# A change to a kernel

A Trainium2 kernel in raw Bass. Each change is traced through the code before it is run; then its result is given, and at the end why.

## The inputs

From the reference program:

~~~python
D_MODEL = 1024
BATCH = 1
SEQ = 256
DEPTH = 2
HEAD_DIM = 64
A_HEADS = D_MODEL // (4 * HEAD_DIM)
A_VDIM = 2 * HEAD_DIM
B_HEADS = D_MODEL // (2 * HEAD_DIM)
C_HEADS = D_MODEL // HEAD_DIM
Q_BLOCK = 128
N_GROUPS = 4
EXPERTS_PER_GROUP = 4
N_EXPERTS = N_GROUPS * EXPERTS_PER_GROUP
TOP_K = 2
D_EXPERT = D_MODEL
MOE_BLOCK = 128
EPS = 1e-6
N_EVEN = (DEPTH + 1) // 2
N_ODD = DEPTH // 2
kernel_name = 'hybrid_diff_stickbreak_fox_hmoe'
_drawn_inputs = setup_inputs
def setup_inputs(seed: int = 0) -> dict:
    key = jax.random.key(seed)
    ks = iter(jax.random.split(key, 32))
    nrm = lambda shape, scale: jax.random.normal(next(ks), shape, jnp.float32) * scale
    gain = lambda shape: 1.0 + nrm(shape, 0.02)
    d = D_MODEL
    return {
        'x': nrm((BATCH, SEQ, d), 1.0),
        'norm_mix_g': gain((DEPTH, d)),
        'norm_ffn_g': gain((DEPTH, d)),
        'ab_w_in': nrm((N_EVEN, d, 3 * d), d ** -0.5),
        'a_q_gain': gain((N_EVEN, HEAD_DIM)),
        'a_k_gain': gain((N_EVEN, HEAD_DIM)),
        'a_lam_q1': nrm((N_EVEN, HEAD_DIM), 0.1),
        'a_lam_k1': nrm((N_EVEN, HEAD_DIM), 0.1),
        'a_lam_q2': nrm((N_EVEN, HEAD_DIM), 0.1),
        'a_lam_k2': nrm((N_EVEN, HEAD_DIM), 0.1),
        'a_subln_g': gain((N_EVEN, A_VDIM)),
        'ab_w_out': nrm((N_EVEN, d, d), d ** -0.5),
        'c_w_in': nrm((N_ODD, d, 3 * d + C_HEADS), d ** -0.5),
        'c_b_f': jax.random.uniform(next(ks), (N_ODD, C_HEADS), jnp.float32, 2.0, 5.0),
        'c_q_gain': gain((N_ODD, HEAD_DIM)),
        'c_k_gain': gain((N_ODD, HEAD_DIM)),
        'c_w_out': nrm((N_ODD, d, d), d ** -0.5),
        'moe_w_group': nrm((DEPTH, d, N_GROUPS), d ** -0.5),
        'moe_b_group': nrm((DEPTH, N_GROUPS), 0.01),
        'moe_w_router': nrm((DEPTH, d, N_EXPERTS), d ** -0.5),
        'moe_b_router': nrm((DEPTH, N_EXPERTS), 0.01),
        'moe_w_gate': nrm((DEPTH, N_EXPERTS, d, D_EXPERT), d ** -0.5),
        'moe_w_up': nrm((DEPTH, N_EXPERTS, d, D_EXPERT), d ** -0.5),
        'moe_w_down': nrm((DEPTH, N_EXPERTS, D_EXPERT, d), D_EXPERT ** -0.5),
    }
def setup_inputs(seed=0):
    import zlib
    import numpy as np
    out = dict(_drawn_inputs(seed))
    spreads = {}
    factors = {'a_lam_k2': 3.506,
     'c_q_gain': 8.0,
     'c_k_gain': 5.213,
     'moe_b_group': 4.358,
     'moe_b_router': 5.781}
    for name, (base, spread) in spreads.items():
        noise = np.random.default_rng([zlib.crc32(name.encode()), seed]).standard_normal(out[name].shape)
        drawn = base * np.exp(spread * noise) if base else spread * noise
        out[name] = __import__('jax').numpy.asarray(drawn.astype(out[name].dtype))
    for name, factor in factors.items():
        out[name] = (out[name] * factor).astype(out[name].dtype)
    return out
~~~

## The kernel

This version passes the check below. Parts that the changes do not touch are left out, as marked.

~~~python
import math
from contextlib import ExitStack
import concourse.bass as bass
from concourse import mybir
F32 = mybir.dt.float32
F32R = mybir.dt.float32r
BF16 = mybir.dt.bfloat16
I32 = mybir.dt.int32
ALU = mybir.AluOpType
ACT = mybir.ActivationFunctionType
AX_X = mybir.AxisListType.X
P = 128
D = 1024
T = 256
# ... lines 15 to 18 left out
COLS = 512
UNITS = 6
UNIT = SUB * D
HD = 64
A_HEADS, B_HEADS, C_HEADS = 4, 8, 16
JOBS = 8
N_GROUPS, PER_GROUP = 4, 4
N_EXPERTS = N_GROUPS * PER_GROUP
# ... lines 27 to 30 left out
QUAD = 4
# ... lines 32 to 37 left out
SLOTS = 64
ROUNDS = T // SLOTS
EPS = 1e-6
NEG = -1e30
SW = 3 * P
LAYERS = 2
LAM_INIT = 0.8 - 0.6 * math.exp(-0.3 * 0)
STEPS = 2 * UNITS
SCALE = HD ** -0.5
ROOTS_EVEN = 5
# ... lines 48 to 55 stand in the diff
            return ctx.enter_context(nc.semaphore(f"{name}_{layer}"))
        self.rsq_in = shared["rsq_in"]
        self.rsq_guess = shared["rsq_guess"]
        self.hn_ready = shared["hn_ready"]
        self.w_high = shared["w_high"]
        self.w_low = shared["w_low"]
        self.out_psum = shared["out_psum"]
        self.x_mixed = shared["x_mixed"]
        self.ht_psum = shared["ht_psum"]
        self.ht_ready = shared["ht_ready"]
        self.proj_psum = shared["proj_psum"]
        self.proj_out = shared["proj_out"]
# ... lines 68 to 71 left out
        self.squared = sem("squared")
        self.sumsq_psum = sem("sumsq_psum")
        self.root_done = sem("root_done")
# ... lines 75 to 111 left out
def trunk(nc, x, norm_mix_g, norm_ffn_g, ab_w_in, a_q_gain, a_k_gain, a_lam_q1, a_lam_k1, a_lam_q2,
          a_lam_k2, a_subln_g, ab_w_out, c_w_in, c_b_f, c_q_gain, c_k_gain, c_w_out, moe_w_group,
          moe_b_group, moe_w_router, moe_b_router, moe_w_gate, moe_w_up, moe_w_down, out):
    with ExitStack() as ctx:
# ... lines 116 to 151 left out
        squares = [pT_flat[:, COLS * i:COLS * (i + 1)] for i in range(2)]
# ... lines 153 to 171 left out
        slide = sb("slide", [P, 126])
# ... lines 173 to 181 left out
        lam_in = probs_flat[:, SW:SW + 4 * HD].rearrange("p (a b) -> p a b", a=4)
        lam_prod = probs_flat[:, SW + 4 * HD:SW + 6 * HD].rearrange("p (a b) -> p a b", a=2)
        lam_s = sb("lam_s", [P, 4])
# ... lines 185 to 192 left out
        root_y = sb("root_y", [P, T])
        root_t = root_ln
# ... lines 195 to 198 left out
        root_parts = probs_flat[0:96, 5 * T:5 * T + T // 2].bitcast(BF16)
# ... lines 200 to 218 left out
        take = root_y[:, P:P + NT * SLOTS].rearrange("p (t s) -> p t s", t=NT)
# ... lines 220 to 222 left out
        bank = [ctx.enter_context(nc.psum_tensor(f"bank{i}", [P, COLS], F32)) for i in range(8)]
        ACC, GATE, UP, Y, MISC = bank[0:4], bank[4], bank[5], bank[6], bank[7]
        O_BANK, SUM_BANK = bank[6], bank[7]
# ... lines 226 to 238 left out
        lam_sums = sem("lam_sums")
        lam_exp = sem("lam_exp")
# ... lines 241 to 253 left out
        shared = {name: sem(name) for name in (
            "rsq_in", "rsq_guess", "hn_ready", "w_high", "w_low",
            "out_psum", "x_mixed", "ht_psum", "ht_ready",
            "proj_psum", "proj_out", "o_psum", "o_ready", "scores_psum", "exp_done")}
# ... lines 258 to 265 left out
        norm_steps = [sum(2 for k, _ in units if k == "norm") for units in PLAN]
        SUBLN, SUB_AT = 4, JOBS - 2
        def is_b(layer, job):
            return layer == 0 and job >= A_HEADS
        def score_banks(layer, j):
            first = (2, 4, 0)[(j - A_HEADS) % 3] if is_b(layer, j) else 2 + 2 * (j % 2)
            return bank[first:first + 2]
# ... lines 273 to 282 left out
        def expert_rhs(u, s, half):
            return ring[u][:, s * D + HALF * half:s * D + HALF * (half + 1)]
        def maps_before(layer, job):
            return job + max(0, job - A_HEADS) if layer == 0 else 2 * job
        def roots_before(layer, which):
            names = ("mix", "qk") + (("sub",) if layer == 0 else ()) + ("ffn0", "ffn1")
            return names.index(which) + 1 + ROOTS_EVEN * layer
        def place(k, u):
            return PLACES[UNITS * k + u]
        def turns(quad, k):
            return quad * QUAD + k
        def used(s, quad, k, u):
            slot, lap = place(k, u)
# ... lines 296 to 302 stand in the diff
            return normed[:, t, HALF * h:HALF * (h + 1)].rearrange("p (q s) -> p s q", s=SUB)[:, s, :]
        def gains(table, layer, h, n):
            g = table[:, layer, SUB * h:SUB * (h + 1)]
            return g.rearrange("p (c a) -> p c a", a=1).to_broadcast([P, SUB, n])
        def on_diagonal(maps):
            return maps[:, 0:SW].rearrange("p (b k) -> p b k", b=3)[:, 0:3:2, :]
        def map_cols(i):
            return slice(0, P) if i == 0 else slice(P, SW)
        block = ctx.enter_context(nc.Block())
        @block.sync
        def _(sp):
# ... lines 314 to 339 left out
            for i, (q, k) in enumerate(((a_q_gain, a_k_gain), (c_q_gain, c_k_gain))):
                for j, g in enumerate((q, k)):
                    for m in range(2):
                        load(g_qk[HD * m:HD * (m + 1), i, j:j + 1],
# ... lines 344 to 364 left out
            for layer in range(LAYERS):
                s = layers[layer]
                for u in range(UNITS):
                    sp.wait_ge(s.proj_psum, STEPS * layer + 2 * u + 2)
# ... lines 369 to 371 left out
                sp.wait_ge(s.scores_psum, 2 * JOBS * (layer + 1))
                load_unit(layer, OVER_QK, OVER_QK - UNITS, 1)
                sp.wait_ge(s.o_ready, JOBS * layer + JOBS)
# ... lines 375 to 384 left out
                with sp.Fori(0, last_quad) as quad:
                    first = (quad & (N_EXPERTS // QUAD - 1)) * QUAD
                    next_first = ((quad + 1) & (N_EXPERTS // QUAD - 1)) * QUAD
                    for i in [*range(RING + 1, QUAD_UNITS), *range(RING + 1)]:
# ... lines 389 to 395 left out
                        load_unit(layer, slot, u, (first if i > RING else next_first) + k)
# ... lines 397 to 411 left out
        def _(pool):
            steps = [0]
            def own(ins):
                steps[0] += 1
                ins.then_inc(pool_step, 1)
                pool.wait_ge(pool_step, steps[0])
# ... lines 418 to 429 left out
            own(pool.memset(slide[:, :], 0.0))
            for g in range(3):
                made(pool.memset(slide[0:HD, 30 + 32 * g:31 + 32 * g], 1.0))
                made(pool.memset(slide[HD:P, 31 + 32 * g:32 + 32 * g], 1.0))
# ... lines 434 to 462 left out
        def _(act):
            act.preload_act_table_set("natural_log_exp_and_others")
            steps = [0]
            def own(ins):
                steps[0] += 1
                ins.then_inc(act_step, 1)
                act.wait_ge(act_step, steps[0])
# ... lines 470 to 472 left out
            def weights_high(layer, u):
                s = layers[layer]
                act.wait_ge(s.unit_loaded[u], WIN)
                if u >= 2:
                    act.wait_ge(s.proj_psum, STEPS * layer + 2 * (u - 1))
                for h in range(2):
                    part = slice(SUB * h, SUB * (h + 1))
                    act.activation(w_high[u % 2][:, part, :], win_view(u)[:, part, :],
                                   ACT.Copy).then_inc(s.w_high, 1)
            def root_guess(s, n, r, c0, c1, scale=1.0):
                act.wait_ge(s.rsq_in, n)
                own(act.activation(root_ln[0:r, c0:c1], root_x[0:r, c0:c1], ACT.Ln, scale=scale))
                act.activation(root_y[0:r, c0:c1], root_ln[0:r, c0:c1], ACT.Exp, scale=-0.5
                               ).then_inc(s.rsq_guess, 1)
            def slots_free(layer, j):
                s = layers[layer]
                if j >= 2 and is_b(layer, j - 2):
                    act.wait_ge(s.o_psum, JOBS * layer + j - 1)
                elif j >= 2:
                    act.wait_ge(s.t_psum, maps_before(layer, j - 1))
            def exponentials(layer, j):
                s = layers[layer]
                banks = score_banks(layer, j)
                if is_b(layer, j):
                    if j >= 2 and is_b(layer, j - 2):
                        act.wait_ge(s.t_psum, maps_before(layer, j - 1))
                    elif j >= 2:
                        act.wait_ge(s.o_psum, JOBS * layer + j - 1)
                    z = pT[:, 2 * (j % 2):2 * (j % 2) + 2, :]
                    for m in range(2):
                        act.wait_ge(s.scores_psum, 2 * JOBS * layer + 2 * j + m + 1)
                        last = act.activation(z[:, m, :], banks[m][:, 0:SW], ACT.Abs)
                    own(last)
                    own(act.activation(z, z, ACT.Exp, scale=-1.0))
                    act.activation(z, z, ACT.Ln, bias=1.0).then_inc(s.b_ln, 1)
                    return
                for m in range(2):
# ... lines 510 to 514 left out
                    for i in range(NT):
                        k = 2 * m + i
                        last = act.activation(probs[:, slot, map_cols(i)], b[:, map_cols(i)], ACT.Exp,
# ... lines 518 to 520 left out
            def second(layer, j):
                s = layers[layer]
                if is_b(layer, j):
                    slots_free(layer, j)
                    for m in range(2):
                        slot = 2 * (j % 2) + m
                        act.wait_ge(s.t_psum, maps_before(layer, j) + m + 1)
                        act.activation(probs[:, slot, :], score_banks(layer, j)[m][:, 0:SW], ACT.Exp
                                       ).then_inc(s.exp_done, 1)
                    return
                act.wait_ge(s.t_psum, maps_before(layer, j) + 1)
                if j >= 2:
                    act.wait_ge(s.o_psum, JOBS * layer + j - 1)
                act.activation(pT[:, 2 * (j % 2), :], bank[0][:, 0:SW], ACT.Copy).then_inc(s.pt_act, 1)
            def output(layer, j):
                s = layers[layer]
                act.wait_ge(s.o_psum, JOBS * layer + j + 1)
                act.activation(oT[:, j, :], O_BANK[:, 0:T], ACT.Copy).then_inc(s.o_ready, 1)
                if layer == 0 and j < A_HEADS:
                    act.wait_ge(s.o_ready, JOBS * layer + j + 1)
                    act.activation(o_squares[:, j, :], oT[:, j, :], ACT.Square
                                   ).then_inc(s.o_squared, 1)
            for layer in range(LAYERS):
# ... lines 544 to 549 left out
                    sum_squares(s, t)
                root_guess(s, roots_before(layer, "mix"), P, 0, NT)
                if not whole(layer, 0):
                    weights_high(layer, 0)
                act.wait_ge(s.ht_psum, 8 * layer + 4)
                act.wait_ge(s.ht_ready, 8 * layer + 4)
                for h in range(2):
                    part = slice(SUB * h, SUB * (h + 1))
                    act.activation(h_high[:, part, :], hT[:, part, :], ACT.Copy
                                   ).then_inc(tokens_high, 1)
# ... lines 560 to 565 stand in the diff
                        act.wait_ge(s.proj_out, STEPS * layer + j + 1)
                        if done >= 2:
                            act.wait_ge(s.sumsq_psum, done - 1)
                        c = first + 2 * (j % 2)
                        act.activation(squares[done % 2],
                                       qkT[:, c:c + 2, :].rearrange("p a b -> p (a b)"), ACT.Square
                                       ).then_inc(s.squared, 1)
                        done += 1
                    if j == 1 and layer == 1:
                        act.wait_ge(s.forget_abs, 1)
# ... lines 576 to 586 stand in the diff
                    if 1 <= i < JOBS + 1:
                        second(layer, i - 1)
                    if i >= 2:
                        output(layer, i - 2)
                    if layer == 0 and i == SUB_AT:
                        root_guess(s, roots_before(layer, "sub"), P, 0, T)
                for t in range(NT):
                    for h in range(2):
                        act.wait_ge(s.x_mixed, 4 * layer + 2 * t + h + 1)
                        act.activation(unread[2 * t + h],
# ... lines 597 to 599 left out
                    root_guess(s, roots_before(layer, f"ffn{t}"), P, t, t + 1, 1.0 / D)
                    if t == 1:
                        act.wait_ge(rt_shift, layer + 1)
                        act.activation(rt[:, 2], rt[:, 1], ACT.Exp).then_inc(rt_exp, 1)
# ... lines 604 to 608 left out
                act.activation(rt[:, 12, :, 1:2], rt[:, 12, :, 0:1], ACT.Exp).then_inc(rt_gap_exp, 1)
# ... lines 610 to 613 left out
                with act.Fori(0, last_quad + 1) as quad:
                    for k in range(QUAD):
                        now, after = turns(quad, k + 1), turns(quad, k + 2)
                        act.wait_ge(*used(s, quad, k, 1))
                        act.activation(sig, GATE[:, :], ACT.Exp, scale=-1.0).then_inc(s.gate_exp, 1)
# ... lines 619 to 622 left out
        def _(dve):
            steps = [0]
            def own(ins):
                steps[0] += 1
                ins.then_inc(dve_step, 1)
                dve.wait_ge(dve_step, steps[0])
            ts, tt, stt = nc.vector.tensor_scalar, nc.vector.tensor_tensor, nc.vector.scalar_tensor_tensor
            def root_in(s, src, r, c0, c1, count):
                ts(root_x[0:r, c0:c1], src, 1.0 / count, EPS, ALU.mult, ALU.add).then_inc(s.rsq_in, 1)
            def root_out(s, n, r, c0, c1):
                xs, ys, tmp = root_x[0:r, c0:c1], root_y[0:r, c0:c1], root_t[0:r, c0:c1]
                dve.wait_ge(s.rsq_guess, n)
                own(stt(tmp, xs, -0.5, ys, ALU.mult, ALU.mult))
                own(tt(tmp, tmp, ys, ALU.mult))
                return stt(ys, tmp, 1.5, ys, ALU.add, ALU.mult)
            def root(s, n, src, r, c0, c1, count):
                root_in(s, src, r, c0, c1, count)
                return root_out(s, n, r, c0, c1)
            def leave_transposed(layer, n, table, groups, first_bank):
                s = layers[layer]
                for g in groups:
                    t, h = g // 2, g % 2
                    dve.wait_ge(s.ht_psum, 8 * layer + 4 * n + g + 1)
                    tt(hT[:, SUB * h:SUB * (h + 1), P * t:P * (t + 1)],
                       bank[first_bank + g][:, :].rearrange("p (c t) -> p c t", c=SUB),
                       gains(table, layer, h, P), ALU.mult).then_inc(s.ht_ready, 1)
            def mix_norm(layer):
                s = layers[layer]
                dve.wait_ge(squares_summed, 3 * NT * layer + NT)
                own(root(s, roots_before(layer, "mix"), ssq[:, 0:NT], P, 0, NT, D))
                for t in range(NT):
                    ts(hn[:, t, :], x_sb[:, t, :], root_y[:, t:t + 1], None, ALU.mult
# ... lines 655 to 659 left out
            def mixed_and_normed(layer):
                s = layers[layer]
                def add(q):
                    dve.wait_ge(s.out_psum, 4 * layer + q + 1)
                    xq = x_sb[:, q // 2, HALF * (q % 2):HALF * (q % 2 + 1)]
                    tt(xq, bank[2 + q][:, :], xq, ALU.add).then_inc(s.x_mixed, 1)
                def norm(t):
                    xs, ys, tmp = root_x[:, t:t + 1], root_y[:, t:t + 1], root_t[:, t:t + 1]
# ... lines 668 to 670 left out
                    dve.wait_ge(s.rsq_guess, roots_before(layer, f"ffn{t}"))
                    own(stt(tmp, xs, -0.5 / D, ys, ALU.mult, ALU.mult))
                    own(tt(tmp, tmp, ys, ALU.mult))
# ... lines 674 to 683 left out
            def make_tables():
                dve.wait_ge(params_loaded, PARAMS)
                dve.wait_ge(consts_made, CONSTS)
                tt(earlier[:, :, :], desc4[:, :].rearrange("p (a j) -> p a j", a=1).to_broadcast(
# ... lines 688 to 692 left out
                for m in range(2):
                    last = tt(lam_prod[:, m, :], lam_in[:, 2 * m, :], lam_in[:, 2 * m + 1, :], ALU.mult)
                own(last)
                nc.vector.tensor_reduce(lam_s[:, 0:2], lam_prod, AX_X, ALU.add).then_inc(lam_sums, 1)
# ... lines 697 to 700 left out
                dve.wait_ge(lam_exp, 1)
                own(tt(neg_lam[:, :], lam_s[:, 3:4], lam_s[:, 2:3], ALU.subtract))
                own(ts(neg_lam[:, :], neg_lam[:, :], -LAM_INIT, None, ALU.add))
            def first(layer, j):
                s = layers[layer]
                if is_b(layer, j):
                    return
                for m in range(2):
                    slot = 2 * (j % 2) + m
                    dve.wait_ge(s.scores_psum, 2 * JOBS * layer + 2 * j + m + 1)
                    for i in range(NT):
                        k = 2 * m + i
                        last = nc.vector.tensor_reduce(nmax[:, j % 2, k:k + 1],
                                                       score_banks(layer, j)[m][:, map_cols(i)],
                                                       AX_X, ALU.max,
                                                       negate=True)
                    last.then_inc(s.max_ready, 1)
            def second(layer, j):
                s = layers[layer]
                slot = 2 * (j % 2)
                if is_b(layer, j):
                    dve.wait_ge(s.b_ln, j - A_HEADS + 1)
                    for m in range(2):
                        z = pT[:, slot + m, :]
                        own(stt(z, score_banks(layer, j)[m][:, 0:SW], 0.0, z, ALU.max, ALU.add))
                        diagonal = z.rearrange("p (b k) -> p b k", b=3)[:, 0:3:2, :]
                        tt(diagonal, diagonal,
                           strict[:, :].rearrange("p (a k) -> p a k", a=1).to_broadcast([P, 2, P]),
                           ALU.mult).then_inc(s.p_ready, 1)
                    return
                dve.wait_ge(s.exp_done, 2 * JOBS * layer + 2 * j + 2)
                own(nc.vector.reciprocal(rinv[:, j % 2, :], rsum[:, j % 2, :]))
                if layer == 0:
                    own(ts(rinv[:, j % 2, 2:4], rinv[:, j % 2, 2:4], neg_lam[:, :], None, ALU.mult))
                    for i in range(NT):
                        p1 = probs[:, slot, map_cols(i)]
                        last = ts(p1, p1, rinv[:, j % 2, i:i + 1], None, ALU.mult)
                    own(last)
                    for i in range(NT):
                        p1, p2 = probs[:, slot, map_cols(i)], probs[:, slot + 1, map_cols(i)]
                        last = stt(p1, p2, rinv[:, j % 2, 2 + i:3 + i], p1, ALU.mult, ALU.add)
                    last.then_inc(s.p_ready, 1)
                    return
                for m in range(2):
                    for i in range(NT):
                        k = 2 * m + i
                        p1 = probs[:, slot + m, map_cols(i)]
                        last = ts(p1, p1, rinv[:, j % 2, k:k + 1], None, ALU.mult)
                    last.then_inc(s.p_ready, 1)
            def third(layer, j):
# ... lines 751 to 754 left out
                if j >= 2:
                    dve.wait_ge(s.o_psum, JOBS * layer + j - 1)
                nc.vector.tensor_copy(pT[:, 2 * (j % 2) + 1, :], bank[1][:, 0:SW]).then_inc(s.pt_dve, 1)
            def tokens_low(layer):
                for h in range(2):
                    part = slice(SUB * h, SUB * (h + 1))
                    dve.wait_ge(tokens_high, 2 * layer + h + 1)
                    tt(h_low[:, part, :], hT[:, part, :], h_high[:, part, :].bitcast(F32),
                       ALU.subtract).then_inc(tokens_low_made, 1)
            def weights_low(layer, u):
                s = layers[layer]
                for h in range(2):
                    part = slice(SUB * h, SUB * (h + 1))
                    dve.wait_ge(s.w_high, 2 * split(layer, u) + h - 1)
                    tt(w_low[u][:, part, :], win_view(u)[:, part, :],
                       w_high[u % 2][:, part, :].bitcast(F32), ALU.subtract).then_inc(s.w_low, 1)
            def forget_gate(s):
# ... lines 772 to 777 left out
                own(stt(lf, z, 0.0, ln1, ALU.min, ALU.subtract))
# ... lines 779 to 781 left out
                own(tt(z, z, cum[0][:, :], ALU.subtract))
                own(nc.vector.tensor_copy(cum[1][:, :], z))
                own(tt(z, z, cum[1][:, :], ALU.subtract))
                own(nc.vector.tensor_copy(cum[2][:, :], z))
                for g in range(3):
                    r = slice(32 * g, 32 * (g + 1))
# ... lines 788 to 791 left out
            def first_of(row_max, values, out_ap):
                own(tt(rt[:, 3], values, spread(row_max, [P, NT, 4]), ALU.is_equal))
                d = desc4[:, :].rearrange("p (a k) -> p a k", a=1).to_broadcast([P, NT, 4])
                own(tt(rt[:, 4], rt[:, 3], d, ALU.mult))
                own(nc.vector.tensor_reduce(rt[:, 5, :, 0:1], rt[:, 4], AX_X, ALU.max))
                own(tt(out_ap, d, spread(rt[:, 5, :, 0:1], [P, NT, 4]), ALU.is_equal))
            def route(layer):
# ... lines 799 to 802 left out
                for t in range(NT):
                    last = stt(lg[:, t, :], MISC[:, NR * t:NR * (t + 1)], root_y[:, t:t + 1],
                               b_rt[:, layer, :], ALU.mult, ALU.add)
                own(last)
                groups = lg[:, :, 0:N_GROUPS]
                experts = lg[:, :, N_GROUPS:NR].rearrange("p t (g e) -> p t g e", g=N_GROUPS)
                own(reduce(rt[:, 0, :, 0:1], groups, AX_X, ALU.max))
                tt(rt[:, 1], groups, spread(rt[:, 0, :, 0:1], [P, NT, 4]), ALU.subtract
                   ).then_inc(rt_shift, 1)
                first_of(rt[:, 0, :, 0:1], groups, rt[:, 6])
                in_group = rt[:, 6].rearrange("p t (g a) -> p t g a", a=1).to_broadcast(
                    [P, NT, N_GROUPS, PER_GROUP])
                for t in range(NT):
                    last = tt(picked[:, t], experts[:, t], in_group[:, t], ALU.mult)
# ... lines 817 to 826 left out
                tt(pairs(0), other, this, ALU.is_gt)
                own(tt(pairs(1), other, this, ALU.is_equal))
                own(tt(pairs(1), pairs(1), before, ALU.mult))
                own(tt(pairs(0), pairs(0), pairs(1), ALU.add))
                own(reduce(rt[:, 8], pairs(0), AX_X, ALU.add))
                own(ts(rt[:, 10], rt[:, 8], 2.0, None, ALU.is_lt))
                for t in range(NT):
                    last = tt(chosen_bf[:, t].rearrange("p (g e) -> p g e", g=N_GROUPS), in_group[:, t],
# ... lines 835 to 854 left out
                own(tt(rt[:, 11], rt[:, 10], rt[:, 9], ALU.subtract))
                own(tt(rt[:, 5], rt[:, 11], rt[:, 7], ALU.mult))
                own(reduce(rt[:, 0, :, 2:3], rt[:, 5], AX_X, ALU.add))
                tt(rt[:, 12, :, 0:1], rt[:, 0, :, 2:3], rt[:, 0, :, 1:2], ALU.subtract
# ... lines 859 to 865 left out
                own(tt(rt[:, 13, :, 3:4], rt[:, 13, :, 2:3], rt[:, 12, :, 1:2], ALU.mult))
                tt(rt[:, 3], rt[:, 9], spread(rt[:, 13, :, 2:3], [P, NT, 4]), ALU.mult)
                own(tt(rt[:, 4], rt[:, 11], spread(rt[:, 13, :, 3:4], [P, NT, 4]), ALU.mult))
                own(tt(rt[:, 3], rt[:, 3], rt[:, 4], ALU.add))
                for t in range(NT):
                    last = tt(weight_of[:, t, 0:N_EXPERTS].rearrange("p (g e) -> p g e", g=N_GROUPS),
# ... lines 872 to 878 left out
            def make_take(layer, n):
                for t in range(NT):
                    last = ts(take[:, t, :], slot_id[:, 0, :],
                              slot_of[:, t, bass.ds(n, 1)], root_y[:, t:t + 1],
# ... lines 883 to 890 left out
            def leave_tokens(layer, n):
                g = gain_ffn[:, layer, :].rearrange("p (h s a) -> p s h a", h=2, a=1)
                dve.wait_ge(layers[layer].xt_psum, n)
                tt(xT, MISC[:, :].rearrange("p (s h t) -> p s h t", s=SUB, h=2),
                   g.to_broadcast([P, SUB, 2, SLOTS]), ALU.mult).then_inc(layers[layer].xt_ready, 1)
            own(nc.vector.memset(wf3[:, :, :], 0.0))
            nc.vector.memset(b_f[:, :], 0.0).then_inc(forget_zeroed, 1)
            nc.vector.memset(slot_of[:, :, ROUNDS * N_EXPERTS:], -1.0).then_inc(forget_zeroed, 1)
            for layer in range(LAYERS):
                s = layers[layer]
                mix_norm(layer)
                if not whole(layer, 0):
                    weights_low(layer, 0)
                    dve.wait_ge(s.forget_psum, 1)
                    tokens_low(layer)
                spreads = norm_steps[layer]
# ... lines 907 to 913 stand in the diff
                        is_k = 1 if 2 * g >= spreads else 0
                        q2 = qkT[:, 2 * g:2 * g + 2, :].rearrange("p a b -> p (a b)")
                        stt(q2, q2, g_qk[:, layer, is_k:is_k + 1], bank[2 + g % 4][:, :],
                            ALU.mult, ALU.mult).then_inc(s.root_applied, 1)
# ... lines 918 to 923 stand in the diff
                    else:
                        c = at + 2 * (j % 2)
                        dst = qkT[:, c:c + 2, :].rearrange("p a b -> p (a b)")
                    if kind == "scaled":
                        ts(dst, bank[j % 2][:, :], SCALE, None, ALU.mult).then_inc(s.proj_out, 1)
                    else:
                        nc.vector.tensor_copy(dst, bank[j % 2][:, :]).then_inc(s.proj_out, 1)
                    if to_split and j == 0:
                        weights_low(layer, to_split)
                    if whole(layer, 0) and j == 1:
                        tokens_low(layer)
# ... lines 935 to 958 stand in the diff
                    if layer == 0 and i == SUB_AT:
                        dve.wait_ge(s.o_sumsq, 1)
                        root_in(s, SUM_BANK[:, 0:T], P, 0, T, P)
                    if layer == 0 and i == SUB_AT + 1:
                        root_out(s, roots_before(layer, "sub"), P, 0, T).then_inc(s.root_done, 1)
                    if layer == 0 and i == SUB_AT + 2:
                        for g in range(2):
                            dve.wait_ge(s.sub_spread, g + 1)
                            o2 = oT[:, 2 * g:2 * g + 2, :].rearrange("p a b -> p (a b)")
# ... lines 968 to 978 left out
                with dve.Fori(0, last_quad + 1) as quad:
                    for k in range(QUAD):
# ... lines 981 to 986 left out
                        tt(sig, GATE[:, :], sig, ALU.mult).then_inc(s.gate_act, 1)
                        dve.wait_ge(s.gate_act, turns(quad, k + 1))
                        dve.wait_ge(*used(s, quad, k, 3))
                        tt(hid, UP[:, :], sig, ALU.mult).then_inc(s.hid_ready, 1)
# ... lines 991 to 1003 left out
        def _(pe):
            mm = nc.tensor.matmul
            def tokens_across(layer, n, groups, first_bank):
                s = layers[layer]
                for g in groups:
# ... lines 1009 to 1017 left out
            def scores(layer, j):
                s = layers[layer]
                banks = score_banks(layer, j)
                if layer == 0:
                    cq, ck = (j, A_HEADS + j) if j < A_HEADS else (4 + j, 8 + j)
                else:
                    cq, ck = j, JOBS + j
                if is_b(layer, j) and j == A_HEADS + 2:
                    pe.wait_ge(s.pt_act, A_HEADS)
                elif is_b(layer, j) and j > A_HEADS + 2:
                    pe.wait_ge(s.exp_done, 2 * JOBS * layer + 2 * (j - 2))
                elif j >= 2:
                    pe.wait_ge(s.exp_done, 2 * JOBS * layer + 2 * (j - 1))
                if is_b(layer, j):
                    for m in range(2):
                        r = slice(HD * m, HD * (m + 1))
                        mm(banks[m][:, 0:T], qkT[r, ck, 0:P], qkT[r, cq, 0:T], start=True,
                           stop=False, skip_group_check=True)
                    for m in range(2):
                        r = slice(HD * m, HD * (m + 1))
                        mm(banks[m][:, T:SW], qkT[r, ck, P:T], qkT[r, cq, P:T], start=False,
                           stop=False, skip_group_check=True).then_inc(s.scores_psum, 1)
                    return
                for m in range(2):
                    if layer == 0:
                        mm(banks[m][:, 0:SW], ident_bf[:, :], bias_a[:, j, :], start=True, stop=False,
                           skip_group_check=True)
                        continue
                    head = sel_head[:, 2 * j + m:2 * j + m + 1]
                    mm(banks[m][:, 0:SW], head.to_broadcast([96, P]), cum_neg[:, :], start=True,
                       stop=False, skip_group_check=True)
                    mm(on_diagonal(banks[m]), ident_bf[:, :], on_diagonal(mask_causal), start=False,
                       stop=False, skip_group_check=True)
                for i in range(NT):
                    for m in range(2):
                        r = slice(HD * m, HD * (m + 1))
                        last = mm(banks[m][:, map_cols(i)], qkT[r, cq, P * i:P * (i + 1)],
                                  qkT[r, ck, 0:P * (i + 1)], start=False, stop=(i == NT - 1),
                                  skip_group_check=True)
                        if i == NT - 1:
                            last.then_inc(s.scores_psum, 1)
            def across(layer, j):
                s = layers[layer]
                n = maps_before(layer, j)
                for m in range(maps_before(layer, j + 1) - n):
                    slot = 2 * (j % 2) + m
                    pe.wait_ge(s.p_ready, n + m + 1)
                    if is_b(layer, j):
                        b, soft = score_banks(layer, j)[m], pT[:, slot, :]
                        mm(b[:, 0:SW], neg_from[:, :], soft, start=False, stop=False,
                           skip_group_check=True)
                        mm(b[:, P:T], neg_ones[:, :], soft[:, T:SW], start=False, stop=False,
                           skip_group_check=True)
                        mm(on_diagonal(b), ident_bf[:, :], on_diagonal(mask_strict), start=False,
                           stop=True, skip_group_check=True).then_inc(s.t_psum, 1)
                        continue
                    if j >= 1:
                        pe.wait_ge(s.pt_dve if m else s.pt_act, j)
                    for k in range(3):
                        last = nc.tensor.transpose(bank[m][:, P * k:P * (k + 1)],
                                                   probs[:, slot, P * k:P * (k + 1)], ident[:, :])
                    last.then_inc(s.t_psum, 1)
            def weighted_values(layer, j):
                s = layers[layer]
                if is_b(layer, j):
                    pe.wait_ge(s.exp_done, 2 * JOBS * layer + 2 * j + 2)
# ... lines 1084 to 1087 left out
                if j >= 1:
                    pe.wait_ge(s.o_ready, JOBS * layer + j)
                source = probs if is_b(layer, j) else pT
                slot = 2 * (j % 2)
                if layer == 0 and j < A_HEADS:
                    heads = [(slice(0, P), P * j, P)]
                else:
                    at = HALF + P * (j - A_HEADS) if layer == 0 else P * j
                    heads = [(slice(HD * m, HD * (m + 1)), at + HD * m, HD) for m in range(2)]
                for k in range(NT):
                    for m, (r, col, n) in enumerate(heads):
                        w = source[:, slot + m, 0:T] if k == 0 else source[:, slot + m, T:SW]
                        last = mm(O_BANK[r, P * k:T], v_sb[:, k, col:col + n], w, start=(k == 0),
                                  stop=(k == NT - 1), skip_group_check=True)
                last.then_inc(s.o_psum, 1)
            def sub_sums(s):
                pe.wait_ge(s.o_squared, SUBLN)
                for j in range(SUBLN):
                    last = mm(SUM_BANK[32 * j:32 * (j + 1), 0:T], slide_all[:, 31:63],
                              o_squares[:, j, :], start=True, stop=True, skip_group_check=True)
                last.then_inc(s.o_sumsq, 1)
            def sub_spread(s):
                pe.wait_ge(s.root_done, 2)
                for g in range(2):
                    for c in range(2):
                        h = 32 * (2 * g + c)
                        last = mm(SUB_BANKS[g][:, T * c:T * (c + 1)],
                                  ident[:, h:h + 1].to_broadcast([P, P]), root_y[:, :],
# ... lines 1116 to 1118 left out
            for layer in range(LAYERS):
# ... lines 1120 to 1124 left out
                if layer == 1:
                    pe.wait_ge(forget_loaded, FORGET)
                    for c in range(NC):
                        last = mm(O_BANK[0:96, 0:T], wf3[:, c, :], hT[:, c, :], start=(c == 0),
                                  stop=(c == NC - 1))
                    last.then_inc(s.forget_psum, 1)
                normed = norm_steps[layer]
                def spread_roots(g0, g1):
                    for g in range(g0, g1):
                        if g >= 4:
                            pe.wait_ge(s.root_applied, g - 3)
                        for c in range(2):
                            for m in range(2):
                                k = 2 * (2 * g + c) + m
                                last = mm(bank[2 + g % 4][HD * m:HD * (m + 1), T * c:T * (c + 1)],
# ... lines 1140 to 1145 stand in the diff
                    else:
                        pe.wait_ge(tables_made, A_HEADS)
                    pe.wait_ge(s.root_applied, normed)
                    scores(layer, 0)
                    scores(layer, 1)
# ... lines 1151 to 1159 stand in the diff
                    products = [(high, h_high), (low, h_high), (high, h_low)]
                    if whole(layer, u):
                        pe.wait_ge(s.unit_loaded[u], WIN)
                        products = [(win_view(u), hT)]
                    else:
                        pe.wait_ge(s.w_high, 2 * split(layer, u))
                        pe.wait_ge(tokens_high, 2 * layer + 2)
                    for n, (w, x_part) in enumerate(products):
                        if n == 1:
# ... lines 1169 to 1176 stand in the diff
                                if kind == "v":
                                    t = j % 2
                                    last = mm(bank[j % 2][:, :], x_part[:, c, P * t:P * (t + 1)],
                                              w[:, c, :], start=(n == 0 and c == 0),
                                              stop=(final and c == NC - 1))
                                    continue
                                col = P * (2 * (j % 2) + half)
                                last = mm(bank[j % 2][:, T * half:T * (half + 1)],
                                          w[:, c, col:col + P], x_part[:, c, :],
# ... lines 1186 to 1208 stand in the diff
                if layer == 0:
                    pe.wait_ge(s.sub_applied, 2)
                pe.wait_ge(wout_loaded, 32 * (layer + 1))
                pe.wait_ge(s.o_ready, JOBS * layer + JOBS)
                pe.wait_ge(s.exp_done, 2 * JOBS * layer + 2 * JOBS)
                for q in range(4):
                    t, h = q // 2, q % 2
                    for c in range(NC):
                        last = mm(bank[2 + q][:, :], oT[:, c, P * t:P * (t + 1)],
# ... lines 1218 to 1225 left out
                for i in range(NT):
                    for h in range(2):
# ... lines 1228 to 1230 left out
                        for c in range(SUB * h, SUB * (h + 1)):
                            last = mm(MISC[:, NR * i:NR * (i + 1)], hT[:, c, P * i:P * (i + 1)],
                                      w_rt[:, layer, c, :], start=(c == 0), stop=(c == NC - 1))
                last.then_inc(logits_psum, 1)
                def residual(q):
                    mm(ACC[q][:, :], ident[:, :], x_sb[:, q // 2, HALF * (q % 2):HALF * (q % 2 + 1)],
# ... lines 1237 to 1243 left out
                for k, terms in ranks:
                    for n, (w, t) in enumerate(terms):
                        last = mm(Y[:, N_EXPERTS * k:N_EXPERTS * (k + 1)], w[:, :], chosen_bf[:, t, :],
                                  start=(n == 0), stop=(n == len(terms) - 1))
                last.then_inc(rank_psum, 1)
                def gather(n):
                    pe.wait_ge(s.take_ready, n)
                    for t in range(NT):
                        for h in range(2):
                            last = mm(MISC[SLOTS * h:SLOTS * (h + 1), :], take[:, t, :],
# ... lines 1254 to 1262 left out
                def two_halves(b, left, quad, turn, units):
                    for h, u in enumerate(units):
# ... lines 1265 to 1267 left out
                        for k in range(SUB):
                            for half in range(2):
                                last = mm(b[SLOTS * half:SLOTS * (half + 1), :], left(h, k),
                                          expert_rhs(slot, k, half), start=(h == 0 and k == 0),
                                          stop=(h == 1 and k == SUB - 1))
                        last.then_inc(s.unit_used[slot], 1)
                def scatter(count, k):
                    pe.wait_ge(s.giveT_ready, count)
                    pe.wait_ge(s.y_out, count)
                    for t in range(NT):
                        for half in range(2):
                            r = slice(SLOTS * half, SLOTS * (half + 1))
                            mm(ACC[2 * t + half][:, :], giveT[k % 2][r, P * t:P * (t + 1)],
# ... lines 1281 to 1336 left out
~~~

## The check

Each version is built for the chip and then run in the instruction-level simulator with its race detector on. The run must end, and the outputs must be finite and agree with the reference within bounds. A version can fail by a data race, a semaphore race, a deadlock, NaN or inf, wrong values, a read of memory that it has not written, or a refusal by the build. The simulator fills memory that was never written with NaN and refuses most reads of bytes that still belong to an earlier tile.

## Change 1, to the kernel above

~~~diff
--- before.py
+++ after.py
@@ -48,8 +48,8 @@
 EVEN_UNITS = [("norm", 0), ("norm", 4), ("v", 0), ("scaled", 8), ("plain", 12), ("v", HALF)]
 ODD_UNITS = [("norm", 0), ("norm", 4), ("norm", 8), ("norm", 12), ("v", 0), ("v", HALF)]
 PLAN = [EVEN_UNITS, ODD_UNITS]
-SPREAD_FROM = (7, 10)
-EARLY_AT = ((STEPS - 1, 0), (STEPS - 1, 2))
+SPREAD_FROM, SPREAD_TO, SPREAD_AT = (7, 9), (11, 11), (0, 2)
+SCORED, ACROSS = 3, (1, 0)
 class LayerSignals:
     def __init__(self, nc, ctx, layer, shared):
         def sem(name):
@@ -296,7 +296,7 @@
             return s.unit_used[slot], quad * USES[slot] + (lap + 1)
         def spread_by(layer, j):
             groups, first = norm_steps[layer], SPREAD_FROM[layer]
-            return min(groups, max(0, -(-groups * (j - first + 1) // (STEPS - first))))
+            return min(groups, max(0, -(-groups * (j - first + 1) // (SPREAD_TO[layer] - first))))
         def spread(column, shape):
             return column.to_broadcast(shape)
         def by_chunk(normed, t, h, s):
@@ -560,6 +560,8 @@
                 done = 0
                 for j in range(STEPS):
                     kind, first = PLAN[layer][j // 2]
+                    if j == norm_steps[layer]:
+                        root_guess(s, roots_before(layer, "qk"), 96, 0, T)
                     if j % 2 == 0 and j // 2 + 1 < UNITS:
                         weights_high(layer, j // 2 + 1)
                     if kind == "norm":
@@ -576,11 +578,9 @@
                         own(act.activation(forget[2], forget[1], ACT.Exp, scale=-1.0))
                         act.activation(forget[3], forget[2], ACT.Ln, bias=1.0
                                        ).then_inc(s.forget_ln, 1)
-                    if j == norm_steps[layer]:
-                        root_guess(s, roots_before(layer, "qk"), 96, 0, T)
-                        if layer == 0:
-                            act.wait_ge(lam_sums, 1)
-                            act.activation(lam_s[:, 2:4], lam_s[:, 0:2], ACT.Exp).then_inc(lam_exp, 1)
+                    if layer == 0 and j == norm_steps[layer]:
+                        act.wait_ge(lam_sums, 1)
+                        act.activation(lam_s[:, 2:4], lam_s[:, 0:2], ACT.Exp).then_inc(lam_exp, 1)
                 for i in range(JOBS + 2):
                     if i < JOBS:
                         exponentials(layer, i)
@@ -907,7 +907,20 @@
                 for j in range(STEPS):
                     kind, at = PLAN[layer][j // 2]
                     to_split = j // 2 + 1 if j % 2 == 0 and j // 2 + 1 < UNITS else None
-                    if to_split and j > 0:
+                    if j == norm_steps[layer]:
+                        dve.wait_ge(s.sumsq_psum, norm_steps[layer])
+                        own(root(s, roots_before(layer, "qk"), SUM_BANK[0:96, 0:T], 96, 0, T, HD))
+                        own(nc.vector.tensor_copy(root_parts[:, :], root_y[0:96, :]))
+                        own(tt(root_t[0:96, :], root_y[0:96, :], root_parts[:, :], ALU.subtract))
+                        for g in (1, 2):
+                            r = slice(32 * g, 32 * (g + 1))
+                            last = nc.vector.tensor_copy(root_parts[r, :], root_t[r, :])
+                        own(last)
+                        own(tt(root_t[64:96, :], root_t[64:96, :], root_parts[64:96, :],
+                               ALU.subtract))
+                        nc.vector.tensor_copy(root_parts[64:96, :], root_t[64:96, :]
+                                              ).then_inc(s.root_done, 1)
+                    elif to_split and j > 0:
                         weights_low(layer, to_split)
                     for g in range(spread_by(layer, j - 1), spread_by(layer, j)):
                         dve.wait_ge(s.root_spread, g + 1)
@@ -918,6 +931,8 @@
                     if j == STEPS - 1:
                         first(layer, 0)
                         first(layer, 1)
+                        second(layer, 0)
+                        first(layer, 2)
                     dve.wait_ge(s.proj_psum, STEPS * layer + j + 1)
                     if kind == "v":
                         dst = v_sb[:, j % 2, at:at + COLS]
@@ -935,24 +950,13 @@
                     if layer == 1 and j == 1:
                         forget_gate(s)
                     if j == norm_steps[layer]:
-                        dve.wait_ge(s.sumsq_psum, norm_steps[layer])
-                        own(root(s, roots_before(layer, "qk"), SUM_BANK[0:96, 0:T], 96, 0, T, HD))
-                        own(nc.vector.tensor_copy(root_parts[:, :], root_y[0:96, :]))
-                        own(tt(root_t[0:96, :], root_y[0:96, :], root_parts[:, :], ALU.subtract))
-                        for g in (1, 2):
-                            r = slice(32 * g, 32 * (g + 1))
-                            last = nc.vector.tensor_copy(root_parts[r, :], root_t[r, :])
-                        own(last)
-                        own(tt(root_t[64:96, :], root_t[64:96, :], root_parts[64:96, :],
-                               ALU.subtract))
-                        nc.vector.tensor_copy(root_parts[64:96, :], root_t[64:96, :]
-                                              ).then_inc(s.root_done, 1)
+                        weights_low(layer, to_split)
                         if layer == 0:
                             make_tables()
                 for i in range(JOBS + 2):
-                    if 1 <= i < JOBS + 1:
+                    if 2 <= i < JOBS + 1:
                         second(layer, i - 1)
-                    if 1 <= i < JOBS - 1:
+                    if SCORED <= i + 1 < JOBS:
                         first(layer, i + 1)
                     if 1 <= i < JOBS + 1:
                         third(layer, i - 1)
@@ -1140,6 +1144,14 @@
                                           sel_head[:, k:k + 1].to_broadcast([96, HD]),
                                           root_parts[:, :], start=True, stop=True)
                         last.then_inc(s.root_spread, 1)
+                def sums(j):
+                    pe.wait_ge(s.squared, j)
+                    for half in range(2):
+                        c = 2 * (j - 1) + half
+                        last = mm(SUM_BANK[0:96, 0:T], slide[:, 30 - 2 * c:126 - 2 * c],
+                                  squares[(j - 1) % 2][:, T * half:T * (half + 1)],
+                                  start=(c == 0), stop=(c == 2 * normed - 1))
+                    last.then_inc(s.sumsq_psum, 1)
                 def first_scores():
                     if layer == 1:
                         pe.wait_ge(s.cum_ready, 1)
@@ -1151,9 +1163,6 @@
                 for j in range(STEPS):
                     kind, at = PLAN[layer][j // 2]
                     u = j // 2
-                    if spread_by(layer, j):
-                        pe.wait_ge(s.root_done, 1)
-                    spread_roots(spread_by(layer, j - 1), spread_by(layer, j))
                     if j >= 2:
                         pe.wait_ge(s.proj_out, STEPS * layer + j - 1)
                     high, low = w_high[u % 2], w_low[u]
@@ -1169,8 +1178,19 @@
                             pe.wait_ge(s.w_low, 2 * split(layer, u))
                         if n == 2:
                             pe.wait_ge(tokens_low_made, 2 * layer + 2)
-                        if (j, n) == EARLY_AT[layer]:
+                        if j == normed and n == 1:
+                            sums(j)
+                        if n == SPREAD_AT[layer]:
+                            if spread_by(layer, j):
+                                pe.wait_ge(s.root_done, 1)
+                            spread_roots(spread_by(layer, j - 1), spread_by(layer, j))
+                        if (j, n) == (STEPS - 1, 0):
                             first_scores()
+                        if (j, n) == (STEPS - 1, 2):
+                            scores(layer, 2)
+                            if ACROSS[layer]:
+                                pe.wait_ge(s.proj_out, STEPS * layer + STEPS - 1)
+                                across(layer, 0)
                         final = n == len(products) - 1
                         for half in range(1 if kind == "v" else 2):
                             for c in range(NC):
@@ -1186,23 +1206,17 @@
                                           start=(n == 0 and half == 0 and c == 0),
                                           stop=(final and c == NC - 1), skip_group_check=True)
                     last.then_inc(s.proj_psum, 1)
-                    if 1 <= j <= normed:
-                        pe.wait_ge(s.squared, j)
-                        for half in range(2):
-                            c = 2 * (j - 1) + half
-                            last = mm(SUM_BANK[0:96, 0:T], slide[:, 30 - 2 * c:126 - 2 * c],
-                                      squares[(j - 1) % 2][:, T * half:T * (half + 1)],
-                                      start=(c == 0), stop=(c == 2 * normed - 1))
-                        last.then_inc(s.sumsq_psum, 1)
+                    if 1 <= j < normed:
+                        sums(j)
                 pe.wait_ge(s.proj_out, STEPS * layer + STEPS)
                 for i in range(JOBS + 2):
-                    if 1 <= i < JOBS - 1:
+                    if SCORED <= i + 1 < JOBS:
                         scores(layer, i + 1)
                     if i >= 2:
                         weighted_values(layer, i - 2)
                     if layer == 0 and i == SUB_AT:
                         sub_sums(s)
-                    if 1 <= i < JOBS + 1:
+                    if 1 + ACROSS[layer] <= i < JOBS + 1:
                         across(layer, i - 1)
                     if layer == 0 and i == SUB_AT + 2:
                         sub_spread(s)
~~~

### Trace

1. Hunks in order.
 - `SPREAD_FROM/TO/AT`, `SCORED`, `ACROSS` replace `EARLY_AT`: `ACROSS[0] = 1`, `ACROSS[1] = 0`.
 - `spread_by` divides by `SPREAD_TO - first`.
 - ACT: the "qk" `root_guess` moves to the top of step `norm_steps`, before `weights_high`; the lam exponential stays late.
 - DVE: the root block (SUM_BANK, `root_parts`, `root_done`) moves to the top of that step, and that step's `weights_low` moves after the copy.
 - DVE step 11 gains `second(layer, 0)` and `first(layer, 2)`; the job loop drops them.
 - PE: `sums(j)` becomes a function, its last call inside step `normed` at n == 1; `spread_roots` moves to n == `SPREAD_AT`.
 - PE step 11: `first_scores` at n = 0; at n = 2 `scores(layer, 2)` and, in layer 0, `across(layer, 0)` into bank 0.
 - PE job loop bounds shift to match.

2. Spread counts. Even: 4 groups, first 7, divisor 4: j = 6 gives 0, then 1, 2, 3, 4 at j = 7..10, and 4 at j = 11. Odd: 8 groups, first 9, divisor 2: j = 8 gives 0, j = 9 gives 4, j = 10 gives 8, j = 11 gives 8. Every group is spread by j = 10, and PE and DVE call the same function, so trips match.

3. Is n == 1 or n == 2 always reached? A unit that is `whole` has only one product. ACT calls `weights_high(layer, j // 2 + 1)` unconditionally for units 1 to 5, and only unit 0 is tested with `whole(layer, 0)`. The body of `whole` is left out, but the printed code treats units 1 and up as split. The steps in question (4, 8, 9, 10, 11) have u = 2, 4, 5, so three products exist.

4. Does the moved root close a wait cycle? Take layer 0, j = 4.
 - DVE waits `sumsq_psum >= 4` before its copy for step 4. PE reaches `sums(4)` at n == 1 of step 4, after `proj_out >= 3` (DVE step 2), `w_high` and `w_low` of unit 2. Both were produced at step 2 of ACT and DVE.
 - `sums(4)` waits `squared >= 4`, from ACT step 3, which waits `proj_out >= 4`, from DVE step 3. All precede the new DVE wait.
 - ACT at step 4 waits in `root_guess` for `rsq_in`, issued by DVE after the sums; DVE then waits `rsq_guess`. No loop.
 - DVE then waits `proj_psum >= 5`, copies, and calls `weights_low(0, 3)`; ACT's `weights_high(0, 3)` waits `proj_psum >= 4`, already met. ACT then waits `lam_sums`, from `make_tables`, which follows `weights_low`. DVE waits `lam_exp` after signalling `lam_sums`.
 - Layer 1, j = 8: same shape, with `squared >= 8` from ACT step 7, unit 4's low part from DVE step 6, and unit 5's after.
 The chain runs forward each time.

5. The sums' bank. SUM_BANK is bank 7; projections use bank `j % 2`. A bit clear by `start=True` covers only its own bank, as the Trainium skill's PSUM page states, so putting the last pair between products of bank 0 disturbs neither group. The calls are `1 <= j < normed` plus j == normed: 1, 2, 3, 4, so c goes 0..7 and the stop at 7 is met. DVE reads bank 7 only after the last increment.

6. Spread into banks 2..5. Layer 1, j = 9 writes groups 0..3, after `root_done >= 1` from DVE step 8. At j = 10, groups 4..7 wait `root_applied` 1..4; DVE applies groups 0..3 at its own step 9, before waiting for that step's projection. The spread at j = 10, n == 2 also needs `w_low` of unit 5, made in DVE step 8. DVE step 10 waits for `root_spread` from a PE that needs nothing later from DVE. In layer 0 the spread precedes the product at n == 0, and one group per step is applied on DVE in the same step.

7. `first_scores` at (11, 0). It waits `root_applied >= normed`, met at DVE step 10. It writes banks 2, 3 and 4, 5, freed by that wait. Job 2 reads q/k chunks 2 and 6 in layer 0 (normed, chunks 0..7) and 2 and 10 in layer 1. All are already scaled in place.

8. `scores(layer, 2)` at (11, 2) overwrites banks 2, 3. It waits `exp_done >= 16*layer + 2`: job 0's exponentials, reached through `max_ready` from `first(layer, 0)` at DVE step 11. ACT gets there because its step loop needs only earlier steps. DVE order is first 0, first 1, second 0, first 2, then `proj_psum`; PE order is scores 0, 1, two products, scores 2, across, last product. `first(2)` needs scores 2, which needs only ACT and `first(0)`. No cycle.

9. Does `first(2)` overwrite `nmax[:, 0]` while ACT uses it as job 0's bias? `second(layer, 0)` just before waits `exp_done >= 16*layer + 2`, which closes it. `rsum`/`rinv` slot 0: `second(0)` waits for that same count before reading.

10. `across` while step 11 accumulates in bank 1: would transposes destroy its partial sums? `across` runs early only where `ACROSS` is 1, layer 0, and `maps_before(0, 1) - maps_before(0, 0) = 1`, so m = 0 and only bank 0 is written. Bank 0 held step 10, and `pe.wait_ge(s.proj_out, ... + STEPS - 1)` (11) says it was evacuated. In layer 1, with two maps, the call stays in the loop after `proj_out >= 24`. The wait `p_ready >= 1` is met by DVE's `second(0)`, which precedes `first(2)` and its `proj_psum` wait.

11. SBUF overlaps. `root_parts` is probs_flat columns 1280..1407, slot 3 (1152..1535). Job 1's exponentials write slot 3 after `max_ready`, hence after scores 1, which PE issued after the last spread; the TensorE page says matmuls complete in program order. `lam_in`/`lam_prod` lie in slot 1 (384..767), finished by DVE at step 4. ACT's `second(0, 0)` now may write pT slot 0 during step 11; `squares` overlaps it, but the last read was at step 4, before `t_psum`. Other aliases of pT and `w_low` are in left-out lines and remain unseen. Job 2's exponentials into slots 0 and 1 should be held by `slots_free` (t_psum of job 0), though the call site is left out.

12. Loop bookkeeping. `3 <= i + 1 < 8` gives jobs 3..7 for scores and first at i = 2..6; the old loop gave 2..7. DVE `second` from i = 2 gives jobs 1..7. PE `across` in layer 0 starts at i = 2 with job 1, in layer 1 at i = 1 with job 0. Nothing is skipped or doubled. `weighted_values(0)` at i = 2 still follows `across(0)`.

13. Weighing: no fault found. Riskiest is the bank 0 transpose inside step 11, closed by the `proj_out` wait and the single layer-0 map. Residual risk is in unseen aliases of pT, and the hidden head of `exponentials`. The forecast is that it will pass.

Verdict before the run: it passes the check (chance of passing: 84 in 100).

### Result

The version passed the check.

## Why change 1 passed

A near version deadlocked:

~~~text
DeadlockException: Deadlock detected!
simulate(): machine quiescent with 8 timeline(s) still parked — deadlock:
  Core 0: ACT waits for DVE, DVE waits for ACT.
  The program has branches, so an instruction said to be still to come may never run.
  Core 0: ACT is stuck at I-677 (Activation, kernel.py:567): lam_sums (Sem112) is 0 and must be >= 1. DVE I-1209 (TensorReduce, kernel.py:696) would add 1, but comes 8 instructions after I-1196, where DVE is stuck.
[cut]
~~~

From that version to this one:

~~~diff
--- before.py
+++ after.py
@@ -563,7 +563,4 @@
                     if j == norm_steps[layer]:
                         root_guess(s, roots_before(layer, "qk"), 96, 0, T)
-                        if layer == 0:
-                            act.wait_ge(lam_sums, 1)
-                            act.activation(lam_s[:, 2:4], lam_s[:, 0:2], ACT.Exp).then_inc(lam_exp, 1)
                     if j % 2 == 0 and j // 2 + 1 < UNITS:
                         weights_high(layer, j // 2 + 1)
@@ -582,4 +579,7 @@
                         act.activation(forget[3], forget[2], ACT.Ln, bias=1.0
                                        ).then_inc(s.forget_ln, 1)
+                    if layer == 0 and j == norm_steps[layer]:
+                        act.wait_ge(lam_sums, 1)
+                        act.activation(lam_s[:, 2:4], lam_s[:, 0:2], ACT.Exp).then_inc(lam_exp, 1)
                 for i in range(JOBS + 2):
                     if i < JOBS:
~~~

The easiest place to break is layer 0, step 4, where the ACT and DVE queues exchange five signals: `rsq_in`, `rsq_guess`, `w_high`, `lam_sums` and `lam_exp`. In this change DVE runs `weights_low(layer, to_split)` for unit 3 before `make_tables()`. It waits on `s.w_high`, which only ACT's `weights_high(0, 3)` raises to the count needed. `make_tables()` then raises `lam_sums`, on which ACT waits.

ACT must therefore issue `weights_high` before `act.wait_ge(lam_sums, 1)`. The late block `if layer == 0 and j == norm_steps[layer]:` keeps that order. ACT passes `root_guess`, raises `w_high`, and only then waits. `weights_high(0, 3)` itself needs `proj_psum >= 4`, which PE gave in step 3, before the `sums(4)` that DVE awaited.

The near version placed the `lam_sums` wait inside the early `root_guess` block, ahead of `weights_high`. The message shows ACT parked with `lam_sums` at 0, and DVE stuck at I-1196, 8 instructions before the `TensorReduce` I-1209 that would raise it. The part shown says that DVE waits for ACT but not on which semaphore. At this step `weights_high(0, 3)` is all that ACT issues between the two places of the `lam_sums` wait, so the repair points to `s.w_high` in `weights_low`.

The rule comes from the code and the message: ACT and DVE each run their own stream in order, so a wait placed ahead of the increment that its own producer needs closes a cycle. The pass is a simulator result.

On a chip. No chip run of this version is shown, and a pass in the simulator leaves that open.

The trace in hindsight. Step 4 decided it: it ran ACT and DVE through step 4 and put `weights_high(0, 3)` before the `lam_sums` wait, and `weights_low` before `make_tables`. That is the order the near version broke, though step 13 ranked the bank 0 transpose as riskier.

The spread counts, semaphore values, slot columns and loop ranges recount as written.

Step 3 rested on the left-out body of `whole`. Steps 8 and 11 took ACT's wait on `max_ready` from left-out lines of `exponentials`, and step 11 left other aliases of pT and `w_low` open. The pass settles those doubts for the simulator only.

To carry over. When a producer block and a helper call swap order on one engine, check that each wait on the partner engine still stands after the increment which that producer now needs first.
